# A change to a kernel

A Trainium2 kernel in Tile for eight cores. Each change is traced through the code before it is run; then its result is given, and at the end why.

## The inputs

From the reference program:

~~~python
D_MODEL = 1024
BATCH = 1
SEQ = 2048
DEPTH = 2
DEC_BATCH = 1
DEC_SEQ = 256
PAST_LEN = 128
N_MIXERS = 2
N_ATTN_LAYERS = (DEPTH + 1) // 2
N_MLSTM_LAYERS = DEPTH // 2
ATTN_HEADS = 16
ATTN_KV_HEADS = 4
ATTN_GROUP = ATTN_HEADS // ATTN_KV_HEADS
ATTN_HEAD_DIM = D_MODEL // ATTN_HEADS
ATTN_WIDTH = ATTN_HEADS * ATTN_HEAD_DIM
ATTN_KV_WIDTH = ATTN_KV_HEADS * ATTN_HEAD_DIM
ATTN_IN = 2 * ATTN_WIDTH + 2 * ATTN_KV_WIDTH
WINDOW = 128
BLOCK = 128
ROPE_THETA = 10000.0
MLSTM_HEADS = 4
MLSTM_V_DIM = D_MODEL // MLSTM_HEADS
MLSTM_QK_DIM = MLSTM_V_DIM // 2
MLSTM_WIDTH = MLSTM_HEADS * MLSTM_V_DIM
MLSTM_QK_WIDTH = MLSTM_HEADS * MLSTM_QK_DIM
MLSTM_N_GATES = 4 * MLSTM_HEADS
MLSTM_IN = 2 * MLSTM_QK_WIDTH + 3 * MLSTM_WIDTH + MLSTM_N_GATES
CHUNK = 64
EPS = 1e-6
NEG_INIT = -1e30
kernel_name = 'hybrid_swa_mlstm_bidir_encoder'
_drawn_inputs = setup_float32
def setup_float32(seed: int = 0) -> dict:
    key = jax.random.key(0)
    ks = jax.random.split(key, 14)
    f32 = jnp.float32
    x_prompt = jax.random.normal(ks[0], (BATCH, SEQ, D_MODEL), f32)
    x_sample = jax.random.normal(ks[1], (DEC_BATCH, DEC_SEQ, D_MODEL), f32)
    norm_g = 1.0 + 0.02 * jax.random.normal(ks[2], (DEPTH, D_MODEL), f32)
    attn_w_in = jax.random.normal(ks[3], (N_ATTN_LAYERS, D_MODEL, ATTN_IN), f32) * D_MODEL ** -0.5
    attn_sink = 0.5 * jax.random.normal(ks[4], (N_ATTN_LAYERS, ATTN_HEADS), f32)
    attn_w_out = jax.random.normal(ks[5], (N_ATTN_LAYERS, ATTN_WIDTH, D_MODEL), f32) * ATTN_WIDTH ** -0.5
    mlstm_w_in = jax.random.normal(ks[6], (N_MLSTM_LAYERS, D_MODEL, MLSTM_IN), f32) * D_MODEL ** -0.5
    ig_bias = 0.1 * jax.random.normal(ks[7], (N_MLSTM_LAYERS, 2, MLSTM_HEADS), f32)
    fg_bias = jnp.linspace(3.0, 6.0, MLSTM_HEADS, dtype=f32)[None, None, :] + 0.1 * jax.random.normal(ks[8], (N_MLSTM_LAYERS, 2, MLSTM_HEADS), f32)
    mlstm_gate_bias = jnp.stack([ig_bias[:, 0], fg_bias[:, 0], ig_bias[:, 1], fg_bias[:, 1]], axis=1).reshape(N_MLSTM_LAYERS, MLSTM_N_GATES)
    mlstm_head_norm = 1.0 + 0.02 * jax.random.normal(ks[9], (N_MLSTM_LAYERS, MLSTM_WIDTH), f32)
    mlstm_w_out = jax.random.normal(ks[10], (N_MLSTM_LAYERS, MLSTM_WIDTH, D_MODEL), f32) * MLSTM_WIDTH ** -0.5
    final_norm_g = 1.0 + 0.02 * jax.random.normal(ks[11], (D_MODEL,), f32)
    return {'x_prompt': x_prompt, 'x_sample': x_sample, 'norm_g': norm_g,
            'attn_w_in': attn_w_in, 'attn_sink': attn_sink, 'attn_w_out': attn_w_out,
            'mlstm_w_in': mlstm_w_in, 'mlstm_gate_bias': mlstm_gate_bias,
            'mlstm_head_norm': mlstm_head_norm, 'mlstm_w_out': mlstm_w_out,
            'final_norm_g': final_norm_g}
def setup_float32(seed=0):
    import zlib
    import numpy as np
    out = dict(_drawn_inputs(seed))
    spreads = {}
    factors = {'norm_g': 2.82, 'attn_sink': 64.0, 'mlstm_head_norm': 25.545, 'final_norm_g': 7.992}
    for name, (base, spread) in spreads.items():
        noise = np.random.default_rng([zlib.crc32(name.encode()), seed]).standard_normal(out[name].shape)
        drawn = base * np.exp(spread * noise) if base else spread * noise
        out[name] = __import__('jax').numpy.asarray(drawn.astype(out[name].dtype))
    for name, factor in factors.items():
        out[name] = (out[name] * factor).astype(out[name].dtype)
    return out
def setup_inputs():
    return {k: jnp.asarray(v).astype(jnp.bfloat16) for k, v in setup_float32(0).items()}
~~~

## The kernel

This version passes the check below. Parts that the changes do not touch are left out, as marked.

~~~python
import math
import numpy as np
import ml_dtypes
import concourse.bass as bass
import concourse.tile as tile
from concourse import mybir
from concourse.replica_groups import get_cc_xor_peer_info
F32 = mybir.dt.float32
BF = mybir.dt.bfloat16
H = mybir.dt.float16
ALU = mybir.AluOpType
AF = mybir.ActivationFunctionType
# ... lines 13 to 18 left out
def _tables():
# ... lines 20 to 41 left out
    ident = np.eye(128, dtype=np.float32)
# ... lines 43 to 45 left out
    selu = np.zeros((128, 8, 128), np.float32)
# ... lines 47 to 50 left out
    tri = np.triu(np.ones((128, 128), np.float32))
    cbf = np.concatenate([ident, swap, selu.reshape(128, 1024), tri, tri.T], axis=1)
# ... lines 53 to 60 left out
    return mask.astype(bf), rope, cbf.astype(bf), cf, pc
def kernel(tc, ins, outs):
    nc = tc.nc
    P = 128
    mask_d, rope_d, cbf_d, cf_d, pc_d = [nc.inline_tensor(t, name=n) for t, n in zip(_tables(), ["mk", "rp", "cb", "cf", "pc"])]
# ... lines 66 to 73 left out
    with es:
        cpool = es.enter_context(tc.sbuf_pool(name="const", bufs=1))
        wpool = es.enter_context(tc.sbuf_pool(name="wts", bufs=1))
        apool = es.enter_context(tc.sbuf_pool(name="acts", bufs=1))
        tmp = es.enter_context(tc.sbuf_pool(name="tmp", bufs=2))
        ps = es.enter_context(tc.psum_pool(name="ps", bufs=2))
        esA = contextlib.ExitStack()
        ta = esA.enter_context(tc.sbuf_pool(name="tmpA", bufs=2))
        pa = esA.enter_context(tc.sbuf_pool(name="attn", bufs=1))
        pid_s = nc.sync.partition_id()
        pid_a = nc.partition_id([mybir.EngineType.SP, mybir.EngineType.Activation])
        zw = cpool.tile([P, P], H, name="zw")
        nc.gpsimd.memset(zw[:], 0.0)
        epsc = cpool.tile([P, 1], F32, name="epsc")
        nc.gpsimd.memset(epsc[:], EPS)
        xt = [None] * 3
        xt[1] = pa.tile([P, 1024], BF, name="xt1")[:]
        xt[2] = pa.tile([P, 1024], BF, name="xt2")[:]
        xso = pa.tile([32, 1024], BF, name="xso")
        xpb = xp.rearrange("(b p) d -> b p d", p=P)
        xs32 = xs.rearrange("(b p) d -> b p d", p=32)
        def dynload(dst, view, idx, eng):
            eng.dma_start(dst, view[bass.ds(idx, 1), :, :].rearrange("a p d -> (a p) d"))
        def rep_load(dst, src_row, n, eng):
            eng.dma_start(dst, src_row.broadcast_to([P, n]))
        cbf = cpool.tile([P, 256 + 1024 + 256], BF, name="cbf")
        identh = cpool.tile([P, P], H, name="identh")
        grep = cpool.tile([P, 3, 1024], BF, name="grep")
        wq = wpool.tile([P, 8, 1024], BF, name="wq", tag="S1")
        wz = wpool.tile([P, 8, 1024], BF, name="wz", tag="S3")
        wkv = pa.tile([P, 8, 512], BF, name="wkv")
        wiv = wi_d.rearrange("(k p) c -> p k c", p=P)
        ropet = pa.tile([P, 2, 288], F32, name="ropet")
        maskt = pa.tile([P, 1024], BF, name="maskt")
        identf = cpool.tile([P, 128], F32, name="identf")
        pc = cpool.tile([P, 274], F32, name="pc")
        sinkb = cpool.tile([P, 20], BF, name="sinkb")
        gbias = cpool.tile([P, 1], BF, name="gbias")
        nc.gpsimd.memset(gbias[:], 0.0)
        hnb = cpool.tile([P, 8], BF, name="hnb")
        mi = wpool.tile([P, 8, 2064], BF, name="mi", tag="S0")
        miv = mi_d.rearrange("(k p) c -> p k c", p=P)
        ropev = rope_d[bass.ds(pid_s, 1), :, :, :].rearrange("o p a b -> (o p) a b")
        q = nc.sync
        dynload(xt[1], xpb, pid_s * 2, q)
        rep_load(grep[:, 0, :], ins["norm_g"][0:1, :], 1024, nc.scalar)
# ... lines 120 to 130 stand in the diff
        q.dma_start(wq[:, :, 512:1024], wiv[:, :, 512:1024])
        q.dma_start(wz[:, :, 0:512], wiv[:, :, 1536:2048])
        q.dma_start(maskt[:], mask_d[bass.ds(pid_s, 1), :, :].rearrange("o p a -> (o p) a"))
# ... lines 134 to 141 stand in the diff
        nc.gpsimd.memset(mhalf[:], -0.5)
        sum4 = cpool.tile([P, 32], H, name="sum4")
        nsink = cpool.tile([P, 20], F32, name="nsink")
        psink = cpool.tile([P, 20], F32, name="psink")
        gbf = cpool.tile([P, 1], F32, name="gbf")
        hn4 = cpool.tile([P, 8], F32, name="hn4")
        wg = cpool.tile([P, 8, P], BF, name="wg")
        nc.gpsimd.memset(wg[:], 0.0)
        def sink_prep():
            nc.vector.tensor_copy(psink[:, 0:16].rearrange("p (g h j) -> p g h j", g=4, h=2), sinkb[:, 0:16].rearrange("p (g j h) -> p g h j", g=4, h=2))
            for b in range(4):
                nc.vector.tensor_copy(psink[32 * b:32 * b + 32, 16:20].unsqueeze(2), psink[32 * b:32 * b + 32, 0:16].rearrange("p (g b) -> p g b", b=4)[:, :, b:b + 1])
            nc.vector.tensor_scalar(nsink[:], psink[:], -1.0, None, ALU.mult)
        def late_prep():
            nc.vector.tensor_tensor(sum4[:], identh[:, 0:32], identh[:, 32:64], ALU.add)
            nc.vector.tensor_tensor(sum4[:], sum4[:], identh[:, 64:96], ALU.add)
            nc.vector.tensor_tensor(sum4[:], sum4[:], identh[:, 96:128], ALU.add)
# ... lines 159 to 161 left out
            nc.vector.tensor_scalar(hn4[:], hnb[:], 0.25, None, ALU.mult)
        def powr(dst, src, n):
            w = dst.shape[-1]
            nc.gpsimd.tensor_scalar(dst, src, EPS, None, ALU.add)
            nc.gpsimd.tensor_tensor(dst, dst, mhalf[0:n, 0:w], ALU.pow)
        rot_n = [0]
        def psum(shape, dt, tag):
            if not isinstance(tag, str):
                rot_n[0] += 1
                tag = tag[rot_n[0] % len(tag)]
            return ps.tile(shape, dt, name=tag, tag=tag)
        def rsq(dst, src, n):
            nc.scalar.activation(dst, src, AF.Sqrt, bias=epsc[0:n, 0:1])
            nc.vector.reciprocal(dst, dst)
        def norm_scale(x_ap, n, gi, mode):
            sq = tmp.tile([P, 1024], BF, name="sq", tag="sq")
            ss = tmp.tile([P, 1], F32, name="ss", tag="ss", bufs=4)
            rs = tmp.tile([P, 1], F32, name="rs", tag="rs", bufs=4)
            if mode == "dve":
                nc.vector.tensor_tensor_reduce(sq[0:n], x_ap, x_ap, 1.0 / 1024, 0.0, ALU.mult, ALU.add, ss[0:n])
            else:
                nc.scalar.activation(sq[0:n], x_ap, AF.Square, scale=1.0 / 32, accum_out=ss[0:n])
            if mode == "pool":
# ... lines 185 to 191 stand in the diff
            xn = norm_scale(x_ap, n, gi, mode)
# ... lines 193 to 207 stand in the diff
        kso = pa.tile([P, 4, 32], H, name="kso")
        kds = pa.tile([P, 8, 128], H, name="kds")
        vso = pa.tile([32, 256], H, name="vso")
        vsr = pa.tile([32, 8, 256], H, name="vsr")
        vts = pa.tile([P, 2, 256], H, name="vts")
        def rope_apply(dst, raw, rot):
            t1 = ta.tile([P, 288], F32, name="t1", tag="t1")
            t2 = ta.tile([P, 288], F32, name="t2", tag="t2")
            nc.vector.tensor_tensor(t1[:], rot[:], ropet[:, 1, :], ALU.mult)
            nc.vector.tensor_tensor(t2[:], raw[:], ropet[:, 0, :], ALU.mult)
            nc.vector.tensor_tensor(dst, t1[:], t2[:], ALU.add)
# ... lines 219 to 221 left out
        def proj_rope(w_ap_of_k, dst):
            acc = psum([P, 288], F32, ("acc", "s"))
            proj_fm(w_ap_of_k, xn_o, 0, 288, acc[:])
            raw = ta.tile([P, 288], H, name="qraw", tag="qraw")
            nc.scalar.copy(raw[:], acc[:])
            rot = psum([P, 288], F32, "o")
            nc.tensor.matmul(rot[:], swap, raw[:], start=True, stop=True)
            rope_apply(dst, raw, rot)
        with tc.collective(replica_groups=GROUPS, shared_outs=[kv[:, 0, :], kv[:, 3, :], kds[:], vsr[:]], sems=3) as cc:
            for p in range(2):
                proj_rope(lambda k: wkv[:, k, 128 * p:128 + 128 * p], kT[:, p, :])
            for i, (n0, n) in enumerate(((0, 128), (128, 128), (256, 32))):
                acc = psum([P, 256], F32, ("acc", "s"))
                for k in range(8):
                    nc.tensor.matmul(acc[0:n], xn_o[:, k, n0:n0 + n], wkv[:, k, 256:512], start=(k == 0), stop=(k == 7))
                nc.scalar.copy(kv[:, 1 + i, 512:768] if i < 2 else vso[:], acc[0:n])
            for p in range(2):
                for g in range(2):
                    for hf in range(2):
                        eng = nc.vector if hf == 0 else nc.gpsimd
                        u = 2 * p + g
                        eng.tensor_copy(kv[64 * hf:64 * hf + 64, 1:3, 128 * u:128 * u + 128], kT[64 * g:64 * g + 64, p, 0:256].rearrange("p (s t) -> p s t", s=2))
                        eng.tensor_copy(kso[64 * hf:64 * hf + 64, u, :], kT[64 * g:64 * g + 64, p, 256:288])
            for arm in tc.SwitchCoreId([mybir.EngineType.Pool]):
                r = arm.logical % 8
                across = get_cc_xor_peer_info(arm.logical, 4, node_id_4=arm.node_id_4).peer_dma_mask
                for d, src, dst in ((1, 2, 0), (7, 1, 3)):
# ... lines 249 to 251 left out
                    cc.remote_dma(kv[:, dst, :], kv[:, src, :], remote_sem=cc.sems[0], pid=peer.peer_pid, routing_id=peer.peer_routing_id, dma_engine_mask=mask)
            cc.wait_inc(cc.sems[0], 16, acquire=[kv[:, 0, :], kv[:, 3, :]])
            i1 = cc.remote_dma_broadcast_einops(kds[:], kso[:].rearrange("p g t -> p (g t)"), remote_sem=cc.sems[1], repeat="R p f -> S p R f")
            cc.wait_inc(cc.sems[1], i1, acquire=[kds[:]])
            i2 = cc.remote_dma_broadcast_einops(vsr[:], vso[:], remote_sem=cc.sems[2], repeat="R p f -> S p R f")
# ... lines 257 to 263 left out
        wo = wpool.tile([P, 8, 1024], BF, name="wo", tag="S1")
# ... lines 265 to 270 left out
        for lo in range(0, 2048, 512):
# ... lines 272 to 278 left out
        def zproj(p, a):
            acc = psum([P, 288], F32, "acc")
            proj_fm(lambda k: wz[:, k, 128 * (4 * p + a):128 + 128 * (4 * p + a)], xn_o, 0, 288, acc[:])
            th = ta.tile([P, 288], H, name="th", tag="th")
# ... lines 283 to 301 left out
        def softmax_chunk(p, g, qb, fill=()):
# ... lines 303 to 307 left out
            for n_, i in enumerate((0, 2, 1, 3)):
                hf, jj = i // 2, i % 2
# ... lines 310 to 315 left out
        def pv_chunk(p, g, qb, pb, negm, den):
            u = 2 * p + g
            o_ps = psum([P, 2, P], F32, "o")
            for kb in range(3):
                pt = psum([P, 4, P], H, "pt")
# ... lines 321 to 329 left out
            for i in range(4):
                hf, jj = i // 2, i % 2
# ... lines 332 to 348 left out
        def pv_sample(pb, negm, den):
# ... lines 350 to 352 left out
            for kb in range(2):
                pt = psum([P, 4, P], H, "pt")
# ... lines 355 to 369 left out
        def proj32(x, w_of_k, w, pool):
            acc = psum([P, 512], F32, "acc")
            for kk in range(2):
                for g in range(4):
                    nc.tensor.matmul(acc[32 * g:32 * g + 32, 0:w], x[:, 4 * kk + g, 256:288], w_of_k(4 * kk + g), start=(kk == 0), stop=(kk == 1))
            par = pool.tile([P, 512], H, name="par", tag="par")
            nc.scalar.copy(par[:, 0:w], acc[:, 0:w])
            acc2 = psum([32, 512], F32, "acc")
            nc.tensor.matmul(acc2[:, 0:w], sum4[:], par[:, 0:w], start=True, stop=True)
            return acc2
        TT = ((0, 128), (128, 128), (256, 32))
# ... lines 381 to 384 left out
        def vproj(i, pool):
            t0, n = TT[i]
# ... lines 387 to 397 left out
        def oproj(i, hf):
            t0, n = TT[i]
# ... lines 400 to 406 left out
        def onorm(i):
            t0, n = TT[i]
# ... lines 409 to 442 left out
        pm = es.enter_context(tc.sbuf_pool(name="mls", bufs=1, reuse_waits="tile"))
        tm = es.enter_context(tc.sbuf_pool(name="tmpM", bufs=2, reuse_waits="tile"))
        mo = wpool.tile([P, 8, 1024], BF, name="mo", tag="S1")
        q.dma_start(mo[:], mo_d.rearrange("(k p) c -> p k c", p=P))
        R = 36
        eps = epsc[:, 0:1]
# ... lines 449 to 473 left out
        for r0, rev in ((0, False), (32, True)):
# ... lines 475 to 477 left out
        for r0, rev in ((0, False), (32, True)):
# ... lines 479 to 489 left out
        with tc.collective(replica_groups=GROUPS, shared_outs=[G[:]], sems=1) as cc:
            inc = cc.remote_dma_broadcast_einops(G[:], SC[:], remote_sem=cc.sems[0], repeat="R p c -> S p R c")
            cc.wait_inc(cc.sems[0], inc, acquire=[G[:]])
        mq = pm.tile([P, 4, 288], H, name="mq")
        mk = pm.tile([P, 4, 288], H, name="mk")
        for h in range(4):
            acc = psum([P, 288], F32, "acc")
            proj_fm(lambda k: mi[:, k, 512 + 128 * h:640 + 128 * h], xn1, 0, 288, acc[:])
            nc.scalar.activation(mk[:, h, :], acc[:], AF.Copy, scale=128.0 ** -0.5)
        kt = [pm.tile([P, 4, P], H, name=f"kt{i}") for i in range(3)]
        vproj(1, tm)
        for i, (t0, n) in enumerate(TT):
            tp = psum([P, 4, P], H, "pt")
            for h in range(4):
                nc.tensor.transpose(tp[0:n, h, :], mk[:, h, t0:t0 + n], ident)
            nc.vector.tensor_copy(kt[i][0:n], tp[0:n])
        MS = pm.tile([R, 2, 9], F32, name="MS")
        nc.vector.memset(MS[:], 0.0)
        for s in range(2):
            nc.vector.memset(MS[0:4, s, 0:1], NEG)
            nc.vector.memset(MS[32:36, s, 8:9], NEG)
            nc.vector.tensor_tensor_scan(MS[0:4, s, 1:9], G[0:4, :, s], G[0:4, :, 2 + s], NEG, ALU.add, ALU.max)
            nc.vector.tensor_tensor_scan(MS[32:36, s, 0:8][:, ::-1], G[32:36, :, s][:, ::-1], G[32:36, :, 2 + s][:, ::-1], NEG, ALU.add, ALU.max)
        mt = pm.tile([R, 2, 9], F32, name="mt")
        min_ = pm.tile([R, 2], F32, name="min_")
        nc.vector.tensor_tensor(mt[:], MS[:], pc[0:R, 0:18].rearrange("p (s c) -> p s c", s=2), ALU.mult)
        nc.vector.reduce_sum(min_[:], mt[:], axis=AX.X)
        M, W, EN = CM, FA, FG
        mu = pm.tile([R, 2], F32, name="mu")
        nmu = pm.tile([R, 2], F32, name="nmu")
        nc.vector.tensor_tensor(mu[:], min_[:], AM[:], ALU.max)
        nc.vector.tensor_scalar(nmu[:], mu[:], -1.0, None, ALU.mult)
        for s, (lo, hi) in enumerate(SEG):
            nc.scalar.activation(W[:, lo:hi], A[:, lo:hi], AF.Exp, bias=nmu[:, s:s + 1])
        for s, (lo, hi) in enumerate(SEG):
            nc.vector.tensor_scalar(M[:, lo:hi], CM[:, lo:hi], min_[:, s:s + 1], None, ALU.max)
        nc.vector.tensor_tensor(EN[:], M[:], B[:], ALU.add)
        nc.scalar.activation(EN[:], EN[:], AF.Exp, scale=-1.0)
        cols = [pm.tile([P, 3, 64], F32, name=f"cols{i}") for i in range(3)]
        for i, (t0, n) in enumerate(TT):
            tp = psum([P, 3, R], F32, "pt")
            for j, src in enumerate((A, W, EN)):
                nc.tensor.transpose(tp[0:n, j, :], src[:, t0:t0 + n], identf[0:R, 0:R])
            nc.vector.tensor_copy(cols[i][0:n, :, 0:R], tp[0:n])
        CS = pm.tile([P, 8, 2, 2, 130], H, name="CS", tag="cs")
        CR = pm.tile([P, 8, 2, 2, 130], H, name="CR", tag="cr")
        SD = pm.tile([P, 8, 2, 2, 130], H, name="SD", tag="sd")
# ... lines 537 to 540 left out
        for h in range(4):
            for d in range(2):
                r = h + 32 * d
                for s in range(2):
                    cps = psum([P, 257], F32, ("o", "s"))
                    tl = (0, 1) if s == 0 else (2,)
                    for i in tl:
                        n = TT[i][1]
                        kw = tm.tile([P, P], H, name="kw", tag="kw", bufs=4)
                        nc.vector.tensor_scalar(kw[0:n], kt[i][0:n, h, :], cols[i][0:n, 1, r:r + 1], None, ALU.mult)
                        nc.tensor.matmul(cps[:], kw[0:n], V1[i][0:n, h, 0:257], start=(i == tl[0]), stop=(i == tl[-1]))
                    nc.scalar.copy(CS[:, 2 * h, d, s, 0:129], cps[:, 0:129])
                    nc.scalar.copy(CS[:, 2 * h + 1, d, s, 0:128], cps[:, 129:257])
        with tc.collective(replica_groups=GROUPS, shared_outs=[CR[:].rearrange("p u d s c -> p u (d s c)")], sems=1) as cc:
            crv = CR[:].rearrange("p u d s c -> p u (d s c)")
            inc = cc.remote_dma_broadcast_einops(crv, CS[:].rearrange("p u d s c -> p u (d s c)"), remote_sem=cc.sems[0], rearrange="R P S F -> S P R F")
            cc.wait_inc(cc.sems[0], inc, acquire=[crv])
        for h in range(4):
            acc = psum([P, 288], F32, "acc")
# ... lines 560 to 567 stand in the diff
        nc.vector.tensor_tensor(MHL[64:64 + R], M[:], MHL[0:R], ALU.subtract)
        SP = pm.tile([R, 2, 8], F32, name="SP")
        nc.gpsimd.memset(SP[:], 0.0)
        for r0, i0, o0 in ((0, 0, 1), (32, 1, 0)):
            nc.vector.tensor_tensor(SP[r0:r0 + 4], MS[r0:r0 + 4, :, i0:i0 + 8], MS[r0:r0 + 4, :, o0:o0 + 8], ALU.subtract)
            nc.vector.tensor_tensor(SP[r0:r0 + 4], SP[r0:r0 + 4], G[r0:r0 + 4, :, 0:2].rearrange("p c s -> p s c"), ALU.add)
        nc.scalar.activation(SP[:], SP[:], AF.Exp)
        sps = psum([P, 2, 16], F32, "acc")
        for d in range(2):
            nc.tensor.matmul(sps[:, d, :], pc[0:R, 18 + 128 * d:146 + 128 * d], SP[:].rearrange("p s c -> p (s c)"), start=True, stop=True)
# ... lines 578 to 584 stand in the diff
            nc.scalar.activation(th[:], acc[:], AF.Tanh, scale=0.5)
# ... lines 586 to 638 stand in the diff
            for u in range(8):
                nc.tensor.matmul(sr[:, u, :], selu[:, u, 0:32], MHL[:, 256:288], start=True, stop=True)
            eas = tm.tile([32, 8, 32], F32, name="eas", tag="ea")
            for d in range(2):
                nc.vector.tensor_tensor(eas[:, 4 * d:4 * d + 4, :], sr[:, 4 * d:4 * d + 4, :], cols[2][0:32, 0, 32 * d:32 * d + 4].unsqueeze(2).to_broadcast([32, 4, 32]), ALU.add)
            nc.vector.tensor_scalar(eas[:], eas[:], 0.0, None, ALU.min)
            es_ = tm.tile([32, 8, 32], H, name="es_", tag="e")
            nc.scalar.activation(es_[:], eas[:], AF.Exp)
            ss_ = psum([32, 4, 32], F32, "pt")
            for h in range(4):
                nc.tensor.matmul(ss_[:, h, :], mk[:, h, 256:288], mq[:, h, 256:288], start=True, stop=True)
            sms = tm.tile([32, 8, 32], H, name="sms", tag="sdg")
            for d in range(2):
                nc.vector.tensor_tensor(sms[:, 4 * d:4 * d + 4, :], ss_[:], tri[0:32, d:d + 1, 0:32].to_broadcast([32, 4, 32]), ALU.mult)
            nc.vector.tensor_tensor(PTs[:], es_[:], sms[:], ALU.mult)
        LOC = {(0, 0): {0: 128}, (0, 1): {0: 0, 1: 256}, (1, 0): {0: 0, 1: 256}, (1, 1): {1: 128}}
        den = psum([P, 3, 2, 4], F32, "s")
        zero = pm.tile([1, P], H, name="zero")
        nc.gpsimd.memset(zero[:], 0.0)
        nc.tensor.matmul(den[:].rearrange("p i d h -> p (i d h)"), zero[:], zero[:, 0:24], start=True, stop=False)
        def intra(i, h, d):
            u = h + 4 * d
            if i == 2:
                return [(PTs[:, u, :], 2, 32)]
            return [(PT[:, u, o:o + 128], kk, 128) for kk, o in LOC[d, i].items()]
        def den_intra(h):
            for i, (t0, n) in enumerate(TT):
                for d in range(2):
                    for j, (l, kk, kn) in enumerate(intra(i, h, d)):
                        nc.tensor.matmul(den[0:n, i, d, h:h + 1], l, V1[kk][0:kn, h, 128:129], start=False, stop=False)
# ... lines 669 to 674 stand in the diff
        p_gen_sample()
        CI = pm.tile([P, 8, 2, 2, 130], H, name="CI", tag="cs")
        civ = CI[:].rearrange("p u d s c -> p u (d s c)")
        for step in range(7):
            for d in range(2):
                c = step if d == 0 else 7 - step
                nx = c + 1 if d == 0 else c - 1
                for s in range(2):
                    if d == 1 and s == 1:
                        nc.gpsimd.tensor_scalar(SD[:, nx, d, s, 0:129], SD[:, c, d, s, 0:129], spr[:, d, s, c:c + 1], None, ALU.mult)
                        nc.gpsimd.tensor_tensor(SD[:, nx, d, s, 0:129], SD[:, nx, d, s, 0:129], CR[:, c, d, s, 0:129], ALU.add)
                    else:
                        nc.vector.scalar_tensor_tensor(SD[:, nx, d, s, 0:129], SD[:, c, d, s, 0:129], spr[:, d, s, c:c + 1], CR[:, c, d, s, 0:129], ALU.mult, ALU.add)
        with tc.collective(replica_groups=GROUPS, shared_outs=[civ], sems=1) as cc:
            inc = cc.remote_dma_broadcast_einops(civ, SD[:].rearrange("p u d s c -> p u (d s c)"), remote_sem=cc.sems[0], rearrange="R P S F -> S P R F")
            cc.wait_inc(cc.sems[0], inc, acquire=[civ])
        for h in range(1, 4):
            if h < 3:
                ozgate(2 * h)
            p_gen(h, 0)
            p_gen(h, 1)
# ... lines 696 to 702 stand in the diff
        all1 = wpool.tile([P, 8, 1024], BF, name="all1", tag="S3")
        alls = pm.tile([P, 2, 1024], BF, name="alls", tag="cr")
        rn = pm.tile([P, 3, 2, 4], F32, name="rn")
        dummy = pm.tile([P, 1], F32, name="dummy")
        def den_inter():
            for i in range(3):
                t0, n = TT[i]
                s = 0 if i < 2 else 1
                for d in range(2):
                    for h in range(4):
                        nc.tensor.matmul(den[0:n, i, d, h:h + 1], qx[:, h + 4 * d, t0:t0 + n], CI[:, 2 * h, d, s, 128:129], start=False, stop=False)
            nc.tensor.matmul(den[:].rearrange("p i d h -> p (i d h)"), zero[:], zero[:, 0:24], start=False, stop=True)
        def den_tile(i):
            t0, n = TT[i]
            dm = tm.tile([P, 2, 4], F32, name="dm", tag="dm")
            nc.vector.tensor_tensor(dm[0:n], den[0:n, i], cols[i][0:n, 2, :].rearrange("p (d h) -> p d h", d=2)[:, :, 0:4], ALU.max)
            nc.vector.scalar_tensor_tensor(dm[0:n], den[0:n, i], -1.0, dm[0:n], ALU.mult, ALU.max)
            nc.vector.reciprocal(rn[0:n, i], dm[0:n])
        def num_head(i, h):
            t0, n = TT[i]
            s = 0 if i < 2 else 1
            np_ = psum([P, 2, 256], F32, ("o", "pt"))
            for d in range(2):
                for j, (l, kk, kn) in enumerate(intra(i, h, d)):
                    nc.tensor.matmul(np_[0:n, d, :], l, V1[kk][0:kn, h, 0:258].rearrange("p (a c) -> p a c", a=2)[:, :, 0:128], start=(j == 0), stop=False)
                nc.tensor.matmul(np_[0:n, d, :], qx[:, h + 4 * d, t0:t0 + n], CI[:, 2 * h:2 * h + 2, d, s, 0:128], start=False, stop=True)
# ... lines 729 to 739 stand in the diff
            t0, n = TT[i]
            rs = tm.tile([P, 4], F32, name="rs4", tag="rs4")
            rsq(rs[0:n], hss[0:n, i], n)
            dgr = tm.tile([P, 4, P], H, name="dgr", tag="dgr")
# ... lines 744 to 759 stand in the diff
                sq = tmp.tile([P, 1024], BF, name="sq", tag="sq")
                ss = tm.tile([P, 2], F32, name="ss", tag="ss")
                ssl[i] = sq, ss
# ... lines 763 to 769 stand in the diff
                    nc.tensor.matmul(acc[0:n, :], hg[:, k, t0:t0 + n], mo[:, k, c], start=(k == 0), stop=(k == 7))
            nc.vector.tensor_tensor(x1[i][0:n, c], acc[0:n, :], x1[i][0:n, c], ALU.add)
            nc.scalar.activation(sq[0:n, c], x1[i][0:n, c], AF.Square, scale=1.0 / 32, accum_out=ss[0:n, hf:hf + 1])
            if i < 2:
                nc.gpsimd.tensor_tensor(x1g[0:n, c], x1[i][0:n, c], grep[0:n, 2, c], ALU.mult)
        def out_fin(i):
            t0, n = TT[i]
            sq, ss = ssl[i]
            rs = tm.tile([P, 1], F32, name="rs", tag="rs")
            nc.vector.tensor_tensor(ss[0:n, 0:1], ss[0:n, 0:1], ss[0:n, 1:2], ALU.add)
            rsq(rs[0:n], ss[0:n, 0:1], n)
            if i == 2:
                nc.vector.scalar_tensor_tensor(ysm[:], x1[2][0:n, :], rs[0:n, 0:1], grep[0:n, 2, :], ALU.mult, ALU.mult)
            else:
                nc.scalar.activation(yp[0:n, i, 0:512], x1g[0:n, 0:512], AF.Copy, scale=rs[0:n, 0:1])
                nc.vector.tensor_scalar(yp[0:n, i, 512:1024], x1g[0:n, 512:1024], rs[0:n, 0:1], None, ALU.mult)
        outp = outs[0][0].rearrange("(r i p) c -> i p r c", r=8, i=2)
        with tc.collective(replica_groups=GROUPS, shared_outs=[all0[:], all1[:], alls[:]], sems=6) as cc:
            def gather(i):
                buf = (all0, all1, alls)[i]
                for arm in tc.SwitchCoreId([mybir.EngineType.Pool]):
                    r = arm.logical % 8
                    if r == 0:
                        cc.wait_entry_barrier(synchronizes=[all0[:], all1[:], alls[:]])
                        for part, ranks in enumerate(((1, 2, 3), (4, 5, 6, 7))):
# ... lines 795 to 797 left out
                    else:
                        peer = get_cc_xor_peer_info(arm.logical, r, node_id_4=arm.node_id_4)
                        dst = buf[:, r, :] if i < 2 else alls[32 * (r % 4):32 * (r % 4) + 32, r // 4, :]
                        src = yp[:, i, :] if i < 2 else ysm[:]
                        cc.remote_dma(dst, src, remote_sem=cc.sems[2 * i + r // 4], pid=peer.peer_pid, routing_id=peer.peer_routing_id, dma_engine_mask=peer.peer_dma_mask)
            def store(i):
                with tc.If((pid_s if i < 2 else pid_a) == 0):
                    if i < 2:
                        nc.sync.dma_start(outp[i][:, 1:4, :], (all0, all1)[i][:, 1:4, :])
                        nc.sync.dma_start(outp[i][:, 4:8, :], (all0, all1)[i][:, 4:8, :])
# ... lines 808 to 851 stand in the diff
~~~

## The check

Each version is built for the chip and then run in the instruction-level simulator with its race detector on. The run must end, and the outputs must be finite and agree with the reference within bounds. A version can fail by a data race, a semaphore race, a deadlock, NaN or inf, wrong values, a read of memory that it has not written, or a refusal by the build. The simulator fills memory that was never written with NaN and refuses most reads of bytes that still belong to an earlier tile. Tile gives a tile its slot at its first write; tiles of one tag take their slots in the order in which the code first writes them, while other ready work may be reordered; a deadlock over slots is found when the kernel is built.

## Change 1, to the kernel above

~~~diff
--- before.py
+++ after.py
@@ -120,11 +120,6 @@
         dynload(xt[2], xpb, pid_s * 2 + 1, q)
         nc.scalar.dma_start(cbf[:, 0:256], cbf_d[:, 0:256])
         dynload(xso[:], xs32, pid_s, q)
-        warm = cpool.tile([P, 1], F32, name="warm")
-        nc.scalar.activation(warm[:], epsc[:], AF.Sqrt)
-        wps = ps.tile([P, 4, P], F32, name="wps", tag="o")
-        for n_ in range(44):
-            nc.tensor.matmul(wps[:, n_ % 4, :], zw[:], zw[:], start=True, stop=True)
         q.dma_start(wkv[:], wiv[:, :, 1024:1536])
         q.dma_start(ropet[:], ropev)
         q.dma_start(wq[:, :, 0:512], wiv[:, :, 0:512])
@@ -134,8 +129,6 @@
         q.dma_start(sinkb[:, 0:16], ins["attn_sink"][0:1, :].broadcast_to([P, 16]))
         q.dma_start(wz[:, :, 512:1024], wiv[:, :, 2048:2560])
         ident05 = cpool.tile([P, P], H, name="ident05")
-        nc.vector.tensor_scalar(ident05[:], cbf[:, 0:128], 0.5, None, ALU.mult)
-        nc.vector.tensor_copy(identh[:], cbf[:, 0:128])
         ident, swap, selu = identh[:], cbf[:, 128:256], cbf[:, 256:1280].rearrange("p (u m) -> p u m", u=8)
         tri = cbf[:, 1280:1536].rearrange("p (d t) -> p d t", d=2)
         mhalf = cpool.tile([P, 8], F32, name="mhalf")
@@ -185,7 +178,7 @@
                 powr(rs[0:n], ss[0:n], n)
             else:
                 rsq(rs[0:n], ss[0:n], n)
-            xn = tmp.tile([P, 1024], H, name="xn", tag="xn")
+            xn = tmp.tile([P, 1024], H, name="xn", tag="xn", bufs=3)
             nc.vector.scalar_tensor_tensor(xn[0:n], x_ap, rs[0:n, 0:1], grep[0:n, gi, :], ALU.mult, ALU.mult)
             return xn
         def norm_transpose(x_ap, n, gi, dst, mode):
@@ -193,15 +186,28 @@
             tp = psum([P, 8, P], H, "pt")
             for k in range(8):
                 nc.tensor.transpose(tp[:, k, 0:n], xn[0:n, 128 * k:128 * k + 128], ident[0:n, 0:n])
-            if mode == "pool":
-                nc.scalar.copy(dst, tp[:, :, 0:n])
-            else:
-                nc.scalar.copy(dst[:, 0:5, :], tp[:, 0:5, 0:n])
-                nc.vector.tensor_copy(dst[:, 5:8, :], tp[:, 5:8, 0:n])
+            nc.scalar.copy(dst, tp[:, :, 0:n])
         xn_o = pa.tile([P, 8, 288], H, name="xn_o")
-        norm_transpose(xt[1], P, 0, xn_o[:, :, 0:128], "act")
-        norm_transpose(xt[2], P, 0, xn_o[:, :, 128:256], "act")
-        norm_transpose(xso[:], 32, 0, xn_o[:, :, 256:288], "dve")
+        warm = cpool.tile([P, 1], F32, name="warm")
+        wps = ps.tile([P, 4, P], F32, name="wps", tag="o")
+        def warm_pe(k):
+            for n_ in range(k):
+                nc.tensor.matmul(wps[:, n_ % 4, :], zw[:], zw[:], start=True, stop=True)
+        with tc.manual_schedule(engines={mybir.EngineType.PE, mybir.EngineType.Activation, mybir.EngineType.DVE}):
+            nc.scalar.activation(warm[:], epsc[:], AF.Sqrt)
+            nc.vector.tensor_copy(identh[:], cbf[:, 0:128])
+            warm_pe(56)
+            xns = [norm_scale(x, n, 0, "act") for x, n in ((xt[1], P), (xt[2], P), (xso[:], 32))]
+            nc.vector.tensor_scalar(ident05[:], cbf[:, 0:128], 0.5, None, ALU.mult)
+            for i, (t0, n) in enumerate(((0, 128), (128, 128), (256, 32))):
+                tp = psum([P, 8, P], H, "pt")
+                for k in range(8):
+                    nc.tensor.transpose(tp[:, k, 0:n], xns[i][0:n, 128 * k:128 * k + 128], ident[0:n, 0:n])
+                warm_pe((8, 8, 6)[i])
+                if i < 2:
+                    nc.scalar.copy(xn_o[:, :, t0:t0 + n], tp[:, :, 0:n])
+                else:
+                    nc.vector.tensor_copy(xn_o[:, :, t0:t0 + n], tp[:, :, 0:n])
         qT = pa.tile([P, 8, 288], H, name="qT")
         kT = pa.tile([P, 2, 288], H, name="kT")
         kv = pa.tile([P, 4, 768], H, name="kv")
@@ -560,8 +566,10 @@
             proj_fm(lambda k: mi[:, k, 128 * h:128 * h + 128], xn1, 0, 288, acc[:])
             nc.scalar.copy(mq[:, h, :], acc[:])
         XR = pm.tile([R, 288], H, name="XR")
+        xr_d = nc.dram_tensor("xr_d", [R, 288], H)
         for s, (lo, hi) in enumerate(SEG):
             nc.scalar.activation(XR[:, lo:hi], M[:, lo:hi], AF.Exp, scale=-1.0, bias=min_[:, s:s + 1])
+        q.dma_start(xr_d[:, :], XR[:])
         MHL = pm.tile([P, 288], BF, name="MHL")
         nc.gpsimd.memset(MHL[:], 0.0)
         nc.vector.tensor_copy(MHL[0:R], M[:])
@@ -578,7 +586,7 @@
         spr = pm.tile([P, 2, 2, 8], F32, name="spr")
         nc.vector.tensor_copy(spr[:], sps[:].rearrange("p d (s c) -> p d s c", s=2))
         gm = pm.tile([P, 8, 288], H, name="gm")
-        def ozgate(j):
+        def ozgate(j, defer=False):
             acc = psum([P, 288], F32, "acc")
             proj_fm(lambda k: mzw[:, k, 128 * j:128 * j + 128], xn1, 0, 288, acc[:])
             th = tm.tile([P, 288], H, name="th", tag="th")
@@ -586,53 +594,56 @@
             zs = tm.tile([P, 288], H, name="zs", tag="zs")
             nc.scalar.activation(zs[:], acc[:], AF.Copy, scale=hn4[:, j:j + 1])
             u = tm.tile([P, 288], H, name="u", tag="u")
-            nc.vector.scalar_tensor_tensor(u[:], th[:], 1.0, zs[:], ALU.add, ALU.mult)
             acc2 = psum([P, 288], F32, "acc")
             proj_fm(lambda k: mow[:, k, 128 * j:128 * j + 128], xn1, 0, 288, acc2[:])
             to = tm.tile([P, 288], H, name="to", tag="to")
             nc.scalar.activation(to[:], acc2[:], AF.Tanh, scale=0.5)
-            nc.vector.scalar_tensor_tensor(gm[:, j, :], to[:], 1.0, u[:], ALU.add, ALU.mult)
+            def fin():
+                nc.vector.scalar_tensor_tensor(u[:], th[:], 1.0, zs[:], ALU.add, ALU.mult)
+                nc.vector.scalar_tensor_tensor(gm[:, j, :], to[:], 1.0, u[:], ALU.add, ALU.mult)
+            if defer:
+                return fin
+            fin()
         late = wpool.tile([P, 16512], H, name="late", tag="S0")
         carve = [0]
         def take(n, spec, **kw):
             v = late[:, carve[0]:carve[0] + n].rearrange(spec, **kw)
             carve[0] += n
             return v
-        SM = take(3072, "p (h b t) -> p h b t", h=4, b=6)
+        SM = take(2048, "p (h b t) -> p h b t", h=4, b=4)
+        xrb = take(2304, "p (u t) -> p u t", u=8)
         PT = take(3072, "p (u t) -> p u t", u=8)
         qx = take(2304, "p (u t) -> p u t", u=8)
         hs = take(3072, "p (i h v) -> p i h v", i=3, h=4)
         hg = take(2304, "p (k t) -> p k t", k=8)
         hss = pm.tile([P, 3, 4], F32, name="hss")
+        maskm = pm.tile([P, 2, P], BF, name="maskm")
+        nc.gpsimd.tensor_scalar(maskm[:], tri, 1.0, 30000.0, ALU.subtract, ALU.mult)
+        for d in range(2):
+            q.dma_start(xrb[:, 4 * d:4 * d + 4, :], xr_d[32 * d:32 * d + 4, :].unsqueeze(0).broadcast_to([P, 4, 288]))
         def s_gen(h):
             sp_ = psum([P, 4, 128], F32, "pt")
             rhs = mq[:, h, 0:256].rearrange("p (b t) -> p b t", b=2)[:, ::-1, :]
-            for kk in range(2):
-                nc.tensor.matmul(sp_[:, 2 * kk:2 * kk + 2, :], mk[:, h, 128 * kk:128 * kk + 128], rhs, start=True, stop=True)
-            sd = tm.tile([P, 2, 128], H, name="sdg", tag="sdg")
-            nc.scalar.copy(sd[:], sp_[:, 1:3, :])
-            nc.scalar.copy(SM[:, h, 0:6:5, :], sp_[:, 0:4:3, :])
-            for d in range(2):
-                nc.gpsimd.tensor_tensor(SM[:, h, 1 + 2 * d:3 + 2 * d, :], sd[:], tri[:, d:d + 1, :].to_broadcast([P, 2, 128]), ALU.mult)
+            nc.tensor.matmul(sp_[:, 0:2, :], mk[:, h, 0:128], rhs, start=True, stop=True)
+            nc.tensor.matmul(sp_[:, 2:4, :], mk[:, h, 128:256], rhs, start=True, stop=True)
+            nc.scalar.copy(SM[:, h, :, :], sp_[:])
         def p_gen(h, d):
             u = h + 4 * d
             r = h + 32 * d
             rp = psum([P, 288], F32, "pt")
             nc.tensor.matmul(rp[:], selu[:, u, :], MHL[:], start=True, stop=True)
-            ea = tm.tile([P, 3, 128], F32, name="ea", tag="ea")
-            rev = rp[:, 0:256].rearrange("p (b t) -> p b t", b=2)[:, ::-1, :]
-            if d == 0:
-                nc.vector.tensor_scalar(ea[:, 0:2, :], rev, cols[0][:, 0, r:r + 1], 0.0, ALU.add, ALU.min)
-                nc.vector.tensor_scalar(ea[:, 2, :], rp[:, 128:256], cols[1][:, 0, r:r + 1], 0.0, ALU.add, ALU.min)
-            else:
-                nc.vector.tensor_scalar(ea[:, 0, :], rp[:, 0:128], cols[0][:, 0, r:r + 1], 0.0, ALU.add, ALU.min)
-                nc.vector.tensor_scalar(ea[:, 1:3, :], rev, cols[1][:, 0, r:r + 1], 0.0, ALU.add, ALU.min)
-            e = tm.tile([P, 384], H, name="e", tag="e")
-            nc.scalar.activation(e[:], ea[:].rearrange("p b t -> p (b t)"), AF.Exp)
-            nc.vector.tensor_tensor(PT[:, u, :], e[:], SM[:, h, 3 * d:3 * d + 3, :].rearrange("p b t -> p (b t)"), ALU.mult)
-            rq = psum([P, 288], F32, "pt")
-            nc.tensor.matmul(rq[:], selu[0:R, u, :], XR[:], start=True, stop=True)
-            nc.vector.scalar_tensor_tensor(qx[:, u, :], rq[:], -1.0, mq[:, h, :], ALU.mult, ALU.mult)
+            ea = tm.tile([P, 2, 128], F32, name="ea", tag="ea")
+            e = tm.tile([P, 3, 128], H, name="e", tag="e")
+            diag = ((0, 1, 0), (1, 2, 128)) if d == 0 else ((0, 0, 0), (1, 1, 128))
+            for kk, b_, t0 in diag:
+                nc.vector.scalar_tensor_tensor(ea[:, kk, :], rp[:, t0:t0 + 128], cols[kk][:, 0, r:r + 1], maskm[:, d, :], ALU.add, ALU.min)
+            kk, b_, t0 = (0, 0, 128) if d == 0 else (1, 2, 0)
+            nc.scalar.activation(e[:, b_, :], rp[:, t0:t0 + 128], AF.Exp, bias=cols[kk][:, 0, r:r + 1])
+            lo = diag[0][1]
+            nc.scalar.activation(e[:, lo:lo + 2, :], ea[:], AF.Exp)
+            nc.vector.tensor_tensor(PT[:, u, :], e[:].rearrange("p b t -> p (b t)"), SM[:, h, d:d + 3, :].rearrange("p b t -> p (b t)"), ALU.mult)
+        def qx_gen(d):
+            nc.gpsimd.tensor_tensor(qx[:, 4 * d:4 * d + 4, :], xrb[:, 4 * d:4 * d + 4, :], mq[:], ALU.mult)
         PTs = pm.tile([32, 8, 32], H, name="PTs")
         def p_gen_sample():
             sr = psum([32, 8, 32], F32, "pt")
@@ -669,6 +680,8 @@
         for h in range(4):
             s_gen(h)
         ozgate(0)
+        qx_gen(0)
+        qx_gen(1)
         p_gen(0, 0)
         p_gen(0, 1)
         ozgate(1)
@@ -696,7 +709,6 @@
             if h < 3:
                 ozgate(2 * h + 1)
             den_intra(h - 1)
-        den_intra(3)
         yp = pm.tile([P, 2, 1024], BF, name="yp", tag="sd")
         ysm = pm.tile([32, 1024], BF, name="ysm")
         all0 = wpool.tile([P, 8, 1024], BF, name="all0", tag="S2")
@@ -729,11 +741,14 @@
             t1 = tm.tile([P, 256], F32, name="ht1", tag="ht1")
             nc.scalar.activation(t1[0:n], np_[0:n, 0, :], AF.Copy, scale=rn[0:n, i, 0, h:h + 1])
             nc.vector.scalar_tensor_tensor(hs[0:n, i, h, :], np_[0:n, 1, :], rn[0:n, i, 1, h:h + 1], t1[0:n], ALU.mult, ALU.add)
-            sq = tmp.tile([P, 1024], BF, name="sq", tag="sq")
+        def num_sq(i, h):
+            t0, n = TT[i]
             if h % 2 == 0:
-                nc.scalar.activation(sq[0:n, 0:256], hs[0:n, i, h, :], AF.Square, scale=1.0 / 16, accum_out=hss[0:n, i, h:h + 1])
+                sq = tm.tile([P, 256], BF, name="sqa", tag="sqa")
+                nc.scalar.activation(sq[0:n], hs[0:n, i, h, :], AF.Square, scale=1.0 / 16, accum_out=hss[0:n, i, h:h + 1])
             else:
-                nc.vector.tensor_tensor_reduce(sq[0:n, 0:256], hs[0:n, i, h, :], hs[0:n, i, h, :], 1.0 / 256, 0.0, ALU.mult, ALU.add, hss[0:n, i, h:h + 1])
+                sq = tm.tile([P, 256], BF, name="sqd", tag="sqd")
+                nc.vector.tensor_tensor_reduce(sq[0:n], hs[0:n, i, h, :], hs[0:n, i, h, :], 1.0 / 256, 0.0, ALU.mult, ALU.add, hss[0:n, i, h:h + 1])
         x1g = late[:, 14464:16512].bitcast(F32)
         dgrs = {}
         def prep(i):
@@ -744,16 +759,27 @@
             for h in range(4):
                 nc.vector.tensor_scalar(dgr[0:n, h, 0:n], ident[0:n, 0:n], rs[0:n, h:h + 1], None, ALU.mult)
             dgrs[i] = dgr
-        def gate_t(i):
+        def gate_t(i, kks=(0, 1)):
             t0, n = TT[i]
             dgr = dgrs[i]
-            for kk in range(2):
+            for kk in kks:
                 tp = psum([P, 4, P], F32, "pt")
                 for k in range(4):
                     h = 2 * kk + k // 2
                     nc.tensor.matmul(tp[:, k, 0:n], hs[0:n, i, h, 128 * (k % 2):128 * (k % 2) + 128], dgr[0:n, h, 0:n], start=True, stop=True)
                 nc.vector.tensor_tensor(hg[:, 4 * kk:4 * kk + 4, t0:t0 + n], tp[:, :, 0:n], gm[:, 4 * kk:4 * kk + 4, t0:t0 + n], ALU.mult)
         ssl = {}
+        pars = []
+        def out2_mm(hf):
+            acc = psum([P, 512], F32, "acc")
+            for kk in range(2):
+                for g in range(4):
+                    nc.tensor.matmul(acc[32 * g:32 * g + 32, :], hg[:, 4 * kk + g, 256:288], mo[:, 4 * kk + g, 512 * hf:512 * hf + 512], start=(kk == 0), stop=(kk == 1))
+            return acc
+        def out2_par(acc):
+            par = tm.tile([P, 512], H, name="par", tag="par")
+            nc.scalar.copy(par[:], acc[:])
+            pars.append(par)
         def out_half(i, hf):
             t0, n = TT[i]
             if hf == 0:
@@ -763,7 +789,8 @@
             sq, ss = ssl[i]
             c = slice(512 * hf, 512 * hf + 512)
             if i == 2:
-                acc = proj32(hg, lambda k: mo[:, k, c], 512, tm)
+                acc = psum([32, 512], F32, "o")
+                nc.tensor.matmul(acc[:], sum4[:], pars[hf][:], start=True, stop=True)
             else:
                 acc = psum([P, 512], F32, "acc")
                 for k in range(8):
@@ -808,44 +835,66 @@
                     else:
                         nc.scalar.dma_start(outs[1][0][32:128, :], alls[32:128, 0, :])
                         nc.scalar.dma_start(outs[1][0][128:256, :], alls[:, 1, :])
-            den_inter()
-            for i in range(3):
-                den_tile(i)
-            ozgate(6)
-            ozgate(7)
-            for h in range(4):
-                num_head(0, h)
-                if h == 0:
-                    nc.scalar.activation(dummy[:], gm[:, 7, 0:1], AF.Sqrt, scale=0.0, bias=eps)
-            num_head(1, 0)
-            prep(0)
-            num_head(1, 1)
-            gate_t(0)
-            num_head(1, 2)
-            out_half(0, 0)
-            num_head(1, 3)
-            out_half(0, 1)
-            prep(1)
-            gate_t(1)
-            out_fin(0)
+            with tc.manual_schedule(engines={mybir.EngineType.PE, mybir.EngineType.Activation, mybir.EngineType.DVE}):
+                f6 = ozgate(6, True)
+                f7 = ozgate(7, True)
+                nc.scalar.activation(dummy[:], PT[:, 7, 0:1], AF.Sqrt, scale=0.0, bias=eps)
+                den_intra(3)
+                den_inter()
+                den_tile(0)
+                num_head(0, 0)
+                f6()
+                num_head(0, 1)
+                num_sq(0, 0)
+                den_tile(1)
+                den_tile(2)
+                num_head(0, 2)
+                num_sq(0, 1)
+                f7()
+                num_head(0, 3)
+                num_sq(0, 2)
+                num_head(1, 0)
+                num_sq(0, 3)
+                prep(0)
+                num_head(1, 1)
+                num_sq(1, 0)
+                gate_t(0, (0,))
+                num_head(1, 2)
+                num_sq(1, 1)
+                gate_t(0, (1,))
+                num_head(1, 3)
+                num_sq(1, 2)
+                num_head(2, 0)
+                num_sq(1, 3)
+                prep(1)
+                num_head(2, 1)
+                num_sq(2, 0)
+                out_half(0, 0)
+                gate_t(1)
+                num_sq(2, 1)
+                out_half(0, 1)
+                out_fin(0)
+                num_head(2, 2)
+                num_head(2, 3)
+                num_sq(2, 2)
+                num_sq(2, 3)
+                prep(2)
+                out_half(1, 0)
+                gate_t(2)
+                out_half(1, 1)
+                accs = [out2_mm(hf) for hf in range(2)]
+                out_fin(1)
+                for acc in accs:
+                    out2_par(acc)
+                out_half(2, 0)
+                out_half(2, 1)
+                out_fin(2)
             nc.sync.dma_start(outp[0][:, 0, :], yp[:, 0, :])
             gather(0)
             store(0)
-            num_head(2, 0)
-            num_head(2, 1)
-            out_half(1, 0)
-            out_half(1, 1)
-            num_head(2, 2)
-            num_head(2, 3)
-            out_fin(1)
             nc.sync.dma_start(outp[1][:, 0, :], yp[:, 1, :])
             gather(1)
             store(1)
-            prep(2)
-            gate_t(2)
-            out_half(2, 0)
-            out_half(2, 1)
-            out_fin(2)
             nc.scalar.dma_start(outs[1][0][0:32, :], ysm[:])
             gather(2)
             store(2)
~~~

### Trace

1. Hunks in order.
 - Opening: `warm`, `wps` (tag "o"), `identh`, `ident05` move down. `xn` gets bufs=3. The first three norms enter a manual schedule on PE, Activation and DVE.
 - `xr_d`: new DRAM tensor [36,288] fp16, written from `XR`.
 - `ozgate`: gains `defer`, with its two DVE ops in `fin`.
 - Carving of `late`: `SM` becomes 2048, `xrb` of 2304 is added. New `maskm`.
 - `s_gen`, `p_gen`, `qx_gen`: new mask arithmetic. `qx` now comes from `xrb`.
 - `num_sq`: split out, with tags "sqa" and "sqd".
 - `gate_t` by halves; `out2_mm`/`out2_par`; `out_half(2, ...)` uses tag "o".
 - The tail is reordered under a manual schedule; gathers and stores come after it.

2. Opening. `ident` is `identh[:]`, and `identh` is copied from `cbf[:, 0:128]` before the transposes in code order. `wps` is first written by `warm_pe(56)`, after `zw` is memset. Each warm matmul is start and stop, and nobody reads its bank. Do the three live `xn` tiles fit? bufs=3 gives three slots for the three entries of `xns`, so no later norm waits on a transpose. The tp tiles use tag "pt", two slots; the third waits for the ScalarE copy of the first, which is queued before the third's transposes. This closes.

3. `qx`. Previously `rq` was `selu[0:R]` times `XR`, followed by -1.0. In `p_gen`, `rp` is added to column A and clamped at 0, so `selu` carries the minus sign (its fill is left out); dropping -1.0 along with `selu` is consistent. Row check: u = 4d+h reads `xr_d` row 32d+h, and r = h+32d. They match. `XR` is written over both segments before the store. Fp16 goes to fp16, so no cast on the SP queue.

4. Question: is the load of `xr_d` ordered after its store? Both are `q.dma_start`. The Trainium skill's DMA page says one queue does not order two DMAs; the later one needs the earlier one's completion semaphore. Tile would have to supply that wait by tracking the DRAM tensor. No printed line shows whether it does for `nc.dram_tensor`. This stays an open risk, not a finding.

5. `p_gen`. `SM[:, h, :, :]` holds blocks (kk0,b1), (kk0,b0), (kk1,b1), (kk1,b0). For d=0, `SM[:, h, 0:3]` meets e blocks 0 (kk0, t0=128), 1 (kk0, t0=0), 2 (kk1, t0=128). For d=1, `SM[:, h, 1:4]` meets (kk0,0), (kk1,128), (kk1,0). Both agree with `LOC`. `maskm` is (tri-1)*30000, which is 0 or about -30000; min with rp+A keeps the old clamp on the diagonal and exp gives 0 elsewhere. `scalar_tensor_tensor` has one PSUM tensor, `rp`, and one SBUF tensor, `maskm`, which is legal. `qx_gen` on Pool touches only SBUF.

6. Carving, by hand, in fp16 elements.
 - `SM` 0–2048.
 - `xrb` 2048–4352.
 - `PT` 4352–7424.
 - `qx` 7424–9728.
 - `hs` 9728–12800.
 - `hg` 12800–15104.

 The tile has 16512, so `take` itself fits. But another view is set by constants: `x1g = late[:, 14464:16512].bitcast(F32)`. Before the change, `hg` ended at 3072+3072+2304+3072+2304 = 13824, below 14464. Now it ends at 15104, so 640 elements are shared. Inside `hg` these are offsets 1664–2304: k=5 for t from 224, and all of k=6 and k=7. On the `x1g` side they are fp32 columns 0–319.

7. Are the two live together? In the tail, `gate_t(0, (0,))` and `gate_t(0, (1,))` write `hg[:, 0:8, 0:128]`. `out_half(0, 0)` reads all eight k, then runs `nc.gpsimd.tensor_tensor(x1g[0:n, c], ...)` with c = 0:512, i.e. late 14464–15488. Next, `gate_t(1)` rewrites only t 128–255. Then `out_half(0, 1)` multiplies `hg[:, k, 0:128]` for k=0..7. For k=6 these are late 14528–14655, now `x1g` columns 32–95; for k=7, late 14816–14943, columns 176–239. No line regenerates them in between.

8. Would a wait save it? Both views belong to the tile `late`. Dependency waits make the second matmul read after the Pool write; they order the damage and cannot keep both values. The other direction fails too: `gate_t(1)` writes k=6,7 at t 128–255 over `x1g` columns that `out_fin(0)` still reads.

9. What do the matmuls see? Even t is the low half of an fp32 product, odd t the high half. `grep` is bf16; even if x1 is bf16, a product of two 8-bit significands leaves the low half's top eight bits varied: sign, five exponent bits, two fraction bits. About 1 in 32 has all-ones exponent, which is fp16 inf or NaN. An even t sums 256 such words over the two k, so about eight are non-finite. NaN or inf therefore enters `acc` in nearly every even row, then `x1[0]`, `ss`, and `rs`, which scales the whole row of `yp`.

10. Remaining tail. `accs` holds both "acc" slots until `out2_par`, and `out_half(2, ...)` takes "o", so nothing waits on a held slot. `f6` and `f7` keep two each of th, zs, to in two-buffer tags. `out_fin(1)` does not use "acc". No slot cycle appears. `out2_mm` also reads `hg` k=6,7 at t 256–287, written by `gate_t(2)` after `out_half(1, 0)`; the later c = 512:1024 write starts at 15488, above `hg`.

11. Weighing. The overlap of `hg` and `x1g` is certain on every schedule, and its bit patterns give non-finite numbers rather than merely wrong ones. The DRAM round trip through `xr_d` is earlier but only possible. The forecast is that the version fails, first by NaN or inf from `out_half(0, 1)`.

Verdict before the run: it produces NaN or inf (chance of passing: 4 in 100).

### Result

The version produced NaN or inf.

~~~text
concourse.bass_interp.WorkerFailure: Worker process crashed during simulation: 1 (exit code 1), 2 (exit code 1), 3 (exit code 1), 4 (exit code 1), 5 (exit code 1), 6 (exit code 1), 7 (exit code 1), 8 (exit code 1)
Worker 1 raised bass_rust.NonfiniteError: the PE array's copy of I-3495's weights has 277 nan elements, 1.690673828125%
(The other workers' errors are in this exception's `raised`, and on stderr.)
~~~

## Trying a fix

Step 7 found it: I-3495's weights fit `hg[:, 6, 0:128]` or `hg[:, 7, 0:128]` in `out_half(0, 1)`; 277 of 16384 elements is 1.69%, near step 9's rate over 8192 low halves. Repair: give `x1g` 2048 dead elements; `SM` has exactly that, last read by `p_gen(3, 1)`.

~~~diff
--- before.py
+++ after.py
@@ -750,5 +750,5 @@
                 sq = tm.tile([P, 256], BF, name="sqd", tag="sqd")
                 nc.vector.tensor_tensor_reduce(sq[0:n], hs[0:n, i, h, :], hs[0:n, i, h, :], 1.0 / 256, 0.0, ALU.mult, ALU.add, hss[0:n, i, h:h + 1])
-        x1g = late[:, 14464:16512].bitcast(F32)
+        x1g = late[:, 0:2048].bitcast(F32)
         dgrs = {}
         def prep(i):
~~~

`x1g` then covers only elements 0 to 2047, clear of `xrb`, `PT`, `qx`, `hs` and `hg`. The space total stays 16512, and the Pool writes need only follow `p_gen` reads that come earlier. `out_fin(0)` still reads before `out_half(1, 0)` rewrites. The remaining risks are older ones that the crash may have hidden: the `xr_d` round trip, the new gather order and rounding. They look moderate, so a pass is likely. Chance of passing: 85 in 100.

The patched version passed the check.

The pass confirms that moving `x1g` off `hg` is enough in the simulator; it does not show which tile I-3495 loaded, and the patched version was not run on a chip. The patch cures the fault and keeps every hunk of the change. `x1g` now waits for the last reads of `SM`, which come earlier in the code. Another place is after `hg`, with `late` grown to 17152 elements, if SBUF has room.

## Why change 1 failed

Views of one tile share bytes where their ranges overlap, and waits only order the overwrite. The rule comes from the code: `x1g` is placed by constants, while `take` places `hg`. Before the change `hg` ended at 13824, below the start of `x1g`, and that gap alone protected these lines.

On a chip the same bytes would be overwritten and the output would be harmed (not run).

The trace in hindsight. Steps 6 and 7 decided it, and both hold; step 9's rate fits the run. Step 3 rested on the left-out fill of `selu` for its sign. Step 9 allowed for an `x1` dtype that is not printed. Step 4's doubt about `xr_d` rested on unseen dependency tracking: the patched version keeps the same store and load and passed, which settles it for the simulator but not for a chip.

To carry over. When a carved buffer gains or resizes a view, re-add every offset and compare the ends with any view of the same tile that is placed by literal constants, then check whether both are live together.
